# A change to a kernel

A Trainium2 kernel in raw Bass. Each change is traced through the code before it is run; then its result is given, and at the end why.

## The inputs

From the reference program:

~~~python
D_MODEL = 2048
BATCH = 1
SEQ = 256
DEPTH = 2
CHUNK = 64
EPS = 1e-6
NEG = -1e30
CONV_K = 4
HD_A = 128
W_A = D_MODEL // 2
H_A = W_A // HD_A
LOOKBACK = 8
BAND = (LOOKBACK + 1) * CHUNK
REL_MAX = 256
H_B = 4
W_B = D_MODEL // 2
HD_B = W_B // H_B
FORGET_BIAS = 3.0
W_C = D_MODEL // 2
N_BLK_C = 8
BLK_C = W_C // N_BLK_C
C_RG = 8.0
HD_D = 128
W_D = D_MODEL // 2
H_D = W_D // HD_D
EV_SIZES = (W_A, W_A, W_A, W_A, W_B, W_B, W_B, W_B, W_B, 2 * H_B)
OD_SIZES = (W_C, W_C, W_D, W_D, W_D, W_D, H_D, H_D)
EV_IN = sum(EV_SIZES)
OD_IN = sum(OD_SIZES)
W_EV = W_A + W_B
W_OD = W_C + W_D
N_EVEN = (DEPTH + 1) // 2
N_ODD = DEPTH // 2
HEAD_DIM = 128
ROPE_THETA = 10000.0
NORM_EPS = 1e-6
A_HEADS = 8
A_WIDTH = A_HEADS * HEAD_DIM
DIL_CONFIGS = ((128, 1), (512, 4), (2048, 16))
B_HEADS = 4
B_VDIM = 2 * HEAD_DIM
B_WIDTH = B_HEADS * B_VDIM
Q_BLOCK = 128
C_HEADS = D_MODEL // HEAD_DIM
C_WIDTH = C_HEADS * HEAD_DIM
MOBA_BLOCK = 256
MOBA_TOPK = 3
MOBA_Q_CHUNK = 16
def setup_inputs(seed=0):
    out = dict(first_inputs(seed))
    for name, value in second_inputs(seed + 1).items():
        if name != "x":
            out[name + "_2"] = value
    return out
def setup_inputs(seed=0):
    import zlib
    import numpy as np
    out = dict(_drawn_inputs(seed))
    spreads = {}
    factors = {'ev_qn_gain': 8.0,
     'ev_kn_gain': 8.0,
     'ev_rel_bias': 4.407,
     'od_conv_c_b': 3.769,
     'od_gate_b': 5.857,
     'od_onorm': 3.052,
     'norm_ab_2': 5.453,
     'subln_ab_2': 8.0,
     'norm_c_2': 8.0,
     'final_norm_2': 2.839}
    for name, (base, spread) in spreads.items():
        noise = np.random.default_rng([zlib.crc32(name.encode()), seed]).standard_normal(out[name].shape)
        drawn = base * np.exp(spread * noise) if base else spread * noise
        out[name] = jnp.asarray(drawn.astype(out[name].dtype))
    for name, factor in factors.items():
        out[name] = (out[name] * factor).astype(out[name].dtype)
    return out
~~~

## The kernel

This version passes the check below. Parts that the changes do not touch are left out, as marked.

~~~python
from contextlib import ExitStack
import concourse.bass as bass
from concourse import mybir
import numpy as np
F32 = mybir.dt.float32
F32R = mybir.dt.float32r
ALU = mybir.AluOpType
ACT = mybir.ActivationFunctionType
AX = mybir.AxisListType.X
D = 2048
KT = 16
EPS = 1e-6
NEG = -1e30
NRAW = 3
# ... lines 15 to 21 left out
VEC = [("n0", 16), ("n1", 16), ("n2", 16), ("n3", 16), ("qg", 1), ("kg", 1), ("cw", 32), ("cb", 8),
       ("dw", 96), ("gb", 16), ("lam", 8), ("eps", 1),
# ... lines 24 to 60 left out
class Queue:
    def __init__(self, sem, us, ends):
        self.sem, self.n, self.items = sem, 0, []
        self.us, self.ends, self.clock = us, ends, 0.0
    def due(self, events):
        return max([self.clock] + [self.ends.get((s.name, v), 0.0) + 0.1 for s, v in events])
    def __call__(self, fn, *after, us=None):
        self.n += 1
        after = flat(after)
        self.clock = self.due(after) + (self.us if us is None else us)
        self.ends[self.sem.name, self.n] = self.clock
        self.items.append((fn, after, self.sem, 1))
        return (self.sem, self.n)
    def dma(self, fn, sem, count, *after, us=0.5):
        after = flat(after)
        self.clock = self.due(after) + us
        self.ends[sem.name, count] = self.clock + 2.0
        self.items.append((fn, after, sem, 16))
        return (sem, count)
    def last(self):
        return (self.sem, self.n)
    def emit(self, eng):
        seen = {}
        for fn, after, sem, by in self.items:
# ... lines 85 to 88 left out
            fn(eng).then_inc(sem, by)
# ... lines 90 to 104 left out
    def get(self):
        n = len(self.aps)
        for d in range(n):
            k = (self.i + d) % n
            if not self.busy[k]:
                self.i = k + 1
                self.busy[k] = True
                return k, self.aps[k], self.rel[k]
        raise RuntimeError("no buffer is free")
# ... lines 114 to 125 left out
def program(nc, I, out, layers=4):
    ctx = ExitStack()
    with ctx:
        def sb(name, cols, dt=F32, where=ctx):
            return where.enter_context(nc.sbuf_tensor(name, [128, cols], dt))
        def sem(name):
            return ctx.enter_context(nc.semaphore(name))
        X = sb("X", 2 * D)
        Y = sb("Y", 2 * D)
        XH = sb("XH", KT * 256, F32R)
        XL = sb("XL", KT * 256, F32R)
        RAW = [sb(f"RAW{i}", 2048) for i in range(NRAW)]
        WH = [sb(f"WH{i}", 1024, F32R) for i in range(NHL)]
# ... lines 139 to 141 left out
        VC = sb("VC", VW)
# ... lines 143 to 147 left out
        with ExitStack() as first:
            S1, S2, S3, S4 = (sb(f"S{i}", 2048, F32, first) for i in range(1, 5))
        YHB, YLB, YHA, YLA = (sb(n, 2048, F32R) for n in ("YHB", "YLB", "YHA", "YLA"))
        S = [S0, S1, S2, S3, S4, S5, S6]
        ACC = [ctx.enter_context(nc.psum_tensor(f"ACC{i}", [128, 512], F32)) for i in range(4)]
        PM = [ctx.enter_context(nc.psum_tensor(f"PM{i}", [128, 512], F32)) for i in range(4)]
        ends = {}
        PE, AC, DV, GP, SP = (Queue(sem(n), us, ends) for n, us in
                              (("s_pe", 0.5), ("s_act", 0.6), ("s_dve", 0.35), ("s_pool", 0.9), ("s_sp", 0.5)))
        s_c0, s_c1, s_dil = sem("s_c0"), sem("s_c1"), sem("s_dil")
        s_x = [sem(f"s_x{i}") for i in range(4)]
        s_raw = [sem(f"s_raw{i}") for i in range(NRAW)]
        s_bias = [sem(f"s_bias{i}") for i in range(2)]
        s_lam, s_tab = sem("s_lam"), sem("s_tab")
        s_gw = sem("s_gw")
        s_fin = sem("s_fin")
        s_out = sem("s_out")
        def con(name, a=0, b=None):
            o, w = COFF[name]
            return C[:, o + a:o + (w if b is None else b)]
        def vec(name, a=0, b=None):
            o, w = VOFF[name]
            return VC[:, o + a:o + (w if b is None else b)]
        def row(name, a=0, b=None):
            o, w = ROFF[name]
            return RB[:, o + a:o + (w if b is None else b)]
        def two(x):
            return x.rearrange("p (t c) -> p t c", t=2)
        ident, ones = con("ident"), con("ones")
        X3, Y3 = two(X[:, :]), two(Y[:, :])
# ... lines 178 to 182 left out
        def tok(i):
            return two(S[i][:, :])
        def feat(i):
            return S[i][:, :].rearrange("p (g c) -> p g c", g=8)
        banks = Ring([p[:, :] for p in PM])
        def everything():
            return [q.last() for q in (PE, AC, DV, GP)]
        small_at = [0]
        def small(n):
            a = small_at[0]
            small_at[0] += n
            assert small_at[0] <= 224
            return SM[:, a:a + n]
# ... lines 196 to 201 stand in the diff
            return SP.dma(lambda e: e.dma_start(X3[:, :, 512 * q:512 * q + 512],
                                                I["x"].rearrange("(t p) c -> p t c", p=128)[:, :, 512 * q:512 * q + 512]), s_x[q], 16, us=1.5)
        SP.dma(lambda e: e.dma_start(C[:, 0:n_id], I["const"][:, 0:n_id]), s_c0, 16)
        x_in = [load_x(0)]
        id_in = AC.dma(lambda e: e.dma_start(VC[:, :], I["vec"]), s_c0, 32)
        con_in = (s_c1, 32)
        loaded = [id_in, con_in]
        def load_rest():
            SP.dma(lambda e: e.dma_start(C[:, n_id:n_dil], I["const"][:, n_id:n_dil]), s_c1, 16, us=3.3)
            SP.dma(lambda e: e.dma_start(RB[:, :], I["row"].partition_broadcast(128)), s_c1, 32)
# ... lines 212 to 253 left out
        jobs, raws = [], []
        def job(w, c0, width, mode, evac, need=None, hooks=None, src=None, order=(0, 1, 2, 3)):
            j = len(jobs)
            jobs.append({"w": w.rearrange("(k p) n -> p k n", p=128), "c0": c0, "n": width, "mode": mode, "evac": evac,
                         "need": need, "hooks": hooks or {}, "src": src or (lambda kt: (XH3[:, kt, :], XL3[:, kt, :])), "done": 0})
            if width < 128:
                raws.append((j, 0, 16))
            else:
                raws.extend((j, 4 * r, 4) for r in order)
            return j
        def run_jobs():
            pieces = []
            for n, (j, k0, nk) in enumerate(raws):
                w = jobs[j]["n"]
                step_k = 2 if nk == 4 else 16
                for h in range(nk // step_k):
                    pieces.append((n, j, k0 + h * step_k, step_k, h * step_k * w))
            left = [sum(p[1] == j for p in pieces) for j in range(len(jobs))]
            raw_free = [()] * NRAW
            mm_done, ready, landed = {}, {}, {}
            def load(n):
                j, k0, nk = raws[n]
                J = jobs[j]
# ... lines 277 to 283 stand in the diff
                k = i % NHL
                src = RAW[n % NRAW][:, at:at + w]
# ... lines 286 to 292 stand in the diff
                    raw_free[n % NRAW] = (a, d)
                    if n + NRAW < len(raws):
                        load(n + NRAW)
            def products(i, acc, after):
                n, j, k0, nk, at = pieces[i]
                J = jobs[j]
                w = J["n"]
                k = i % NHL
                hi = WH[k][:, 0:nk * w].rearrange("p (k n) -> p k n", k=nk)
                lo = WL[k][:, 0:nk * w].rearrange("p (k n) -> p k n", k=nk)
                for kk in range(nk):
                    f, l = J["done"] == 0, J["done"] == KT - 1
                    J["done"] += 1
                    def go(e, kk=kk, f=f, l=l):
                        xh, xl = J["src"](k0 + kk)
                        if w < 128:
                            o = acc[0][0:w, 0:256]
                            e.matmul(o, hi[:, kk, :], xh, start=f, stop=False)
                            e.matmul(o, hi[:, kk, :], xl, start=False, stop=False)
                            m = e.matmul(o, lo[:, kk, :], xh, start=False, stop=l)
                        elif J["mode"] == "tok":
                            for t in range(2):
                                th, tl = xh[:, 128 * t:128 * t + 128], xl[:, 128 * t:128 * t + 128]
                                o = acc[t][:, 0:w]
                                e.matmul(o, th, hi[:, kk, :], start=f, stop=False)
                                e.matmul(o, th, lo[:, kk, :], start=False, stop=False)
                                m = e.matmul(o, tl, hi[:, kk, :], start=False, stop=l)
                        else:
                            for g in range(w // 128):
                                o = acc[g // 2][:, 256 * (g % 2):256 * (g % 2) + 256]
                                wh, wl = (x[:, kk, 128 * g:128 * g + 128] for x in (hi, lo))
                                e.matmul(o, wh, xh, start=f and g % 2 == 0, stop=False, skip_group_check=True)
                                e.matmul(o, wh, xl, start=False, stop=False, skip_group_check=True)
                                m = e.matmul(o, wl, xh, start=False, stop=l, skip_group_check=True)
                        return m
# ... lines 328 to 336 stand in the diff
            acc_free = [(), ()]
            for i, (n, j, k0, nk, at) in enumerate(pieces):
                J = jobs[j]
                acc = [ACC[2 * (j % 2)][:, :], ACC[2 * (j % 2) + 1][:, :]]
                number = J.get("at", 0)
                J["at"] = number + 1
                if number in J["hooks"]:
                    J["hooks"][number]()
                while done < min(i + (LOOK if i else 1) + 1, len(pieces)) and done < i + NHL:
                    split(done)
# ... lines 347 to 349 left out
                if not left[j]:
                    acc_free[j % 2] = flat([J["evac"](acc, mm_done[i])])
                step()
        unread = {}
        def squares_of_x(t, q, after):
            unread["x", q] = AC(lambda e: e.activation(SC[:, 512 * q:512 * q + 512], X3[:, t, 512 * q:512 * q + 512], ACT.Square,
                                                       accum_out=ssq[:, 4 * t + q:4 * t + q + 1]), after, unread.get(("x", q)))
            return unread["x", q]
        xT, rs = {}, {}
        def turn_x(layer, gain, b, after):
            yield after
            for q in (2 * b, 2 * b + 1):
                k, bank, free = banks.get()
                def go(e, q=q, bank=bank):
                    for kk in range(2):
                        for t in range(2):
                            m = e.transpose(bank[:, 256 * kk + 128 * t:256 * kk + 128 * t + 128],
                                            X3[:, t, 256 * q + 128 * kk:256 * q + 128 * kk + 128], ident)
                    return m
                p = PE(go, after, free, id_in)
                a = [AC(lambda e, n=n, bank=bank: e.activation(XH3[:, n, :], bank[:, 256 * (n % 2):256 * (n % 2) + 256], ACT.Copy,
                                                               scale=gain[:, n:n + 1]), p) for n in (2 * q, 2 * q + 1)]
                for n in (2 * q, 2 * q + 1):
                    d = DV(lambda e, n=n, bank=bank: e.scalar_tensor_tensor(XL3[:, n, :], bank[:, 256 * (n % 2):256 * (n % 2) + 256],
                                                                            gain[:, n:n + 1], XH3[:, n, :].bitcast(F32),
# ... lines 375 to 378 left out
        def rms(layer, after):
            a = DV(lambda e: e.tensor_reduce(tot, ssq.rearrange("p (t q) -> p t q", t=2), AX, ALU.add), after, rs.get(("used", layer)))
            b = AC(lambda e: e.activation(rstd, tot, ACT.Sqrt, bias=vec("eps"), scale=1.0 / D), a, id_in)
            rs[layer] = r = DV(lambda e: e.reciprocal(rstd, rstd), b)
            if layer < 4:
                at = ROWR if layer < 2 else S[5][:, 1024:1280]
                d = [DV(lambda e, t=t: e.tensor_scalar(at[:, 128 * t:128 * t + 128], ident, rstd[:, t:t + 1], None, ALU.mult),
                        r, rs.get(("used", layer))) for t in range(2)]
                tables = rs.get("tables", con_in)
# ... lines 388 to 390 left out
                if layer < 2:
                    rs["row", layer] = DV(lambda e: e.tensor_copy(at, bank[:, 0:256]), p)
                else:
                    rs["row", layer] = [DV(lambda e, n=n: e.tensor_tensor(con(n), con(n), bank[:, 0:256], ALU.mult), p, tables,
                                           rs.get(("used", layer))) for n in ("cos", "sin")]
                banks.put(k, rs["row", layer])
            yield
        def turn_y(half, q, dst, after):
            k, bank, free = banks.get()
            def go(e):
                for kk in range(2):
                    for t in range(2):
                        m = e.transpose(bank[:, 256 * kk + 128 * t:256 * kk + 128 * t + 128],
                                        Y3[:, t, 256 * q + 128 * kk:256 * q + 128 * kk + 128], ident)
# ... lines 405 to 409 left out
            a = AC(lambda e: e.activation(h, b2, ACT.Copy), p)
            d = DV(lambda e: e.tensor_tensor(l, b2, h.bitcast(F32), ALU.subtract), a)
            banks.put(k, a, d)
            for kt in (2 * q, 2 * q + 1):
                dst[kt] = [a, d]
        added, last_of = {}, {}
        def out_jobs(layer, w, turned, before, order=(2, 3, 0, 1)):
            def add_x(b):
                def evac(acc, done):
                    c = slice(512 * b, 512 * b + 512)
                    ev = []
                    for t in range(2):
# ... lines 422 to 427 stand in the diff
                        mix.insert(0, g)
                    if b == 3:
                        rs["used", layer + 1] = everything()
                        g = rms(layer + 1, [added[layer, t, q] for t in range(2) for q in range(4)])
                        last_of[layer, "rms"] = g
# ... lines 433 to 444 stand in the diff
        def start_hooks(layer, begin):
            def rest():
                drain(*[last_of[layer - 1, b] for b in range(4) if (layer - 1, b) in last_of])
            return {0: begin, 6: rest}
        def rms_known(layer):
            drain(*[g for g in [last_of.get((layer - 1, "rms"))] if g])
            return rs[layer]
        def copies(dst, layer, after=None):
            def evac(acc, done):
                r = rms_known(layer)
                a = AC(lambda e: e.activation(dst[:, 0, :], acc[0], ACT.Copy, scale=rstd[:, 0:1]), done, after, r)
                d = DV(lambda e: e.tensor_scalar(dst[:, 1, :], acc[1], rstd[:, 1:2], None, ALU.mult), done, after, r)
# ... lines 457 to 474 left out
        def turn_p(src, ready, prings):
            k, bank, free = banks.get()
            def go(e):
                for o, _, _ in BLK:
                    m = e.transpose(bank[:, o:o + 128], src[:, o:o + 128], ident)
# ... lines 480 to 482 left out
            a = AC(lambda e: e.activation(pT, bank[:, 0:384], ACT.Copy), p, pfree)
# ... lines 484 to 492 left out
        def softmax_head(q, kk, qscale, vs, dv, bias, ready, rings, cols, finish, after=(), note=None, h=0, direct=False):
# ... lines 494 to 496 left out
            turned = note is not None
# ... lines 498 to 500 left out
            else:
# ... lines 502 to 510 left out
                a = [AC(lambda e: e.activation(qk[:, 0:256], bank[:, 0:256], ACT.Copy, scale=qscale), p, qfree),
                     AC(lambda e: e.activation(qk[:, 256:512], bank[:, 256:512], ACT.Copy), p, qfree)]
# ... lines 513 to 516 left out
            def scores(e):
                if not turned:
# ... lines 519 to 527 left out
            if turned:
# ... lines 529 to 531 left out
            if turned:
                src, d = b2, p
            else:
                src = sc
                d = DV(lambda e: e.scalar_tensor_tensor(sc, b2[:, 0:384], sscale, bias_ap, ALU.mult, ALU.add), p, sfree, bias_ev)
                banks.put(k2, d)
            m0 = DV(lambda e: e.tensor_reduce(nm[:, 0:1], src[:, 0:128], AX, ALU.max, negate=True), d, after)
            m1 = DV(lambda e: e.tensor_reduce(nm[:, 1:2], src[:, 128:384], AX, ALU.max, negate=True), d)
            x0 = AC(lambda e: e.activation(sc[:, 0:128], src[:, 0:128], ACT.Exp, bias=nm[:, 0:1], accum_out=den[:, 0:1]), m0, m1, sfree)
            x1 = AC(lambda e: e.activation(sc[:, 128:384], src[:, 128:384], ACT.Exp, bias=nm[:, 1:2], accum_out=den[:, 1:2]), m1)
            if turned:
# ... lines 543 to 552 left out
        def silu_times(ydst, after, fring, layer, note):
            def evac(acc, done, func):
                ev, ends = [], []
                r = rms_known(layer)
                for t in range(2):
                    k, f, free = fring.get()
                    a = AC(lambda e, t=t, f=f: e.activation(f, acc[t], func, scale=rstd[:, t:t + 1]), done, free, r)
                    g = GP(lambda e, t=t, f=f: e.tensor_tensor(ydst[:, t, :], ydst[:, t, :], f, ALU.mult), a, after())
# ... lines 561 to 566 left out
        def turn_gated(half, b, turned, after):
            yield after
            for q in (4 * half + 2 * b, 4 * half + 2 * b + 1):
                turn_y(half, q, turned, after)
                yield
        def finish_first(done, has_gate, gate_ev, turned, pairs):
            for pair, need in pairs:
# ... lines 574 to 576 left out
                heads = everything()
                g = [(GP if t else DV)(lambda e, t=t, c=c: e.tensor_tensor(Y3[:, t, c], Y3[:, t, c], tok(0)[:, t, c], ALU.mult),
                                       heads, gate_ev(pair // 2)) for t in range(2)]
                yield g
                turn_y(0, pair, turned, (g, heads))
                yield
        L0 = {}
        def layer0():
            w_in, w_out = I["ev_w_in"], I["ev_w_out"]
            rings = head_rings([])
            qkr, scr, ptr = rings
            bring = Ring([S[6][:, 256 * i:256 * i + 256] for i in range(2)])
            fring = Ring([S[6][:, 768 + 512 * i:1280 + 512 * i] for i in range(2)])
            g8, nF = two(small(16)), two(small(8))
            lf, av = (two(small(8)) for _ in range(2))
            tmp8 = two(small(8))
            qks = small(1)
            ssA = [two(small(16)) for _ in range(2)]
            hc = [small(8) for _ in range(4)]
            ev, turned = {}, {}
            squares = []
            def first_x(b):
                if b < 4:
                    for _ in turn_x(0, vec("n0"), b, x_in[b]):
                        pass
                if b:
                    squares.extend(squares_of_x(t, b - 1, x_in[b - 1]) for t in range(2))
            def first_rms():
                last_of[-1, "rms"] = rms(0, squares)
                mix.append(last_of[-1, "rms"])
            def feat_evac(name, s, b):
                def evac(acc, done):
                    rms_known(0)
                    f = S[s][:, 1024 * b:1024 * b + 1024]
                    rw = ROWR.unsqueeze(1).broadcast_to([128, 2, 256])
                    ev[name, b] = [DV(lambda e, i=i: e.tensor_tensor(two(f[:, 512 * i:512 * i + 512]), two(acc[i]), rw, ALU.mult),
                                      done, rs["row", 0]) for i in range(2)]
                    return ev[name, b]
                return evac
            def tok_evac(name, s, b):
                def evac(acc, done):
# ... lines 618 to 622 left out
                    if name == "va" and b == 1:
# ... lines 624 to 626 left out
                        L0["first"] = finish_first(L0["done"], lambda b: ("za", b) in ev, lambda b: ev["za", b], turned,
# ... lines 628 to 631 left out
            def gif_evac(acc, done):
                L0["gif"] = few_rows(acc, done, 8, S[5][:, 0:256], ())
# ... lines 634 to 636 left out
            def gates():
                r = rms_known(0)
                yield L0["gif"]
                kb, b8, p = turn_rows(S[5][:, 0:256], 8, L0["gif"])
                ev["gif"] = [DV(lambda e, t=t: e.scalar_tensor_tensor(g8[:, t, :], b8[:, 8 * t:8 * t + 8], rstd[:, t:t + 1], row("ifb"),
# ... lines 642 to 646 left out
                a2 = AC(lambda e: e.activation(tmp8, tmp8, ACT.Exp, scale=-1.0), a1)
# ... lines 648 to 662 left out
            def mlstm(h):
                c = hc[h % 2]
                before = L0.get(("mlast", h - 2))
# ... lines 666 to 677 left out
                n0 = DV(lambda e: e.tensor_reduce(nM[:, 0:1], sc[:, 0:128], AX, ALU.max, negate=True), d0, before)
# ... lines 679 to 682 left out
                m0 = DV(lambda e: e.tensor_tensor(mt, nM, nF[:, :, h], ALU.add), n2, before)
# ... lines 684 to 694 left out
                e0 = DV(lambda e: e.scalar_tensor_tensor(P[:, 0:128], bank1[:, 0:128], 1.0 / 16, sc[:, 0:128], ALU.mult,
                                                         ALU.mult, accum_out=den[:, 0:1]), p2, x0, p, before)
# ... lines 697 to 711 left out
                for t in range(2):
                    o.append(DV(lambda e, t=t: e.tensor_scalar(Y3[:, t, 1024 + 256 * h:1280 + 256 * h], bank2[:, 256 * t:256 * t + 256],
# ... lines 714 to 717 left out
            def qk_evac(name, s, b, ss):
                def evac(acc, done):
                    r = rms_known(0)
                    dst = tok(s)[:, :, 512 * b:512 * b + 512]
                    o, free = [], []
                    for t in range(2):
                        d = DV(lambda e, t=t: e.tensor_scalar(dst[:, t, :], acc[t], rstd[:, t:t + 1], None, ALU.mult), done, r)
                        o.append(d)
                        free.append(d)
                        for h in range(4):
                            jk = S[6][:, 1792:1920]
                            unread["qk"] = AC(lambda e, t=t, h=h: e.activation(jk, dst[:, t, 128 * h:128 * h + 128], ACT.Square,
                                                                               accum_out=ss[:, t, 4 * b + h:4 * b + h + 1]),
                                              d, unread.get("qk"))
                            o.append(unread["qk"])
# ... lines 733 to 736 left out
            def attention():
                bias_ev = {}
                def load_bias(h):
                    k, b, free = bring.get()
                    src = bass.AP(I["ev_rel_bias"].tensor, 513 * h + 129, [[1, 128], [1, 256]])
                    t1 = GP.dma(lambda e: e.dma_start(b, src), s_bias[k], 16 * (h // 2 + 1), free)
                    bias_ev[h] = (k, b, GP(lambda e: e.memset(b[0:64, 0:64], NEG), t1))
                load_bias(0)
                load_bias(1)
                gq = DV(lambda e: e.scalar_tensor_tensor(qks, vec("qg"), 128.0 ** -0.5, vec("kg"), ALU.mult, ALU.mult), loaded)
                ready = {}
                for j, (name, s) in enumerate((("qa", 3), ("ka", 4))):
                    a = AC(lambda e, j=j: e.activation(ssA[j], ssA[j], ACT.Sqrt, bias=vec("eps"), scale=1.0 / 128),
                           ev[name, 0], ev[name, 1])
                    r = DV(lambda e, j=j: e.reciprocal(ssA[j], ssA[j]), a)
                    for b in range(2):
                        for t in range(2):
                            v = tok(s)[:, t, 512 * b:512 * b + 512].rearrange("p (h c) -> p h c", h=4)
                            m = ssA[j][:, t, 4 * b:4 * b + 4].unsqueeze(2).broadcast_to([128, 4, 128])
                            eng = DV if t else GP
                            ready[name, b, t] = eng(lambda e, v=v, m=m: e.tensor_tensor(v, v, m, ALU.mult), r, ev[name, b])
                yield
                def head(h):
                    cols = slice(128 * h, 128 * h + 128)
                    kb, bap, bev = bias_ev[h]
                    def finish(bank, den, after):
                        o = [AC(lambda e, t=t: e.activation(Y3[:, t, cols], bank[:, 128 * t:128 * t + 128], ACT.Copy,
                                                            scale=den[:, t:t + 1]), after) for t in range(2)]
# ... lines 765 to 779 left out
            def gate_b(name, b, func):
                y = Y3[:, :, 1024 + 512 * b:1536 + 512 * b]
                def note(ends):
                    ev[name, b] = ends
                    if name == "zb":
                        g = turn_gated(1, b, turned, ends)
# ... lines 786 to 791 left out
            def za_evac(b):
                def evac(acc, done):
                    r = rms_known(0)
                    d = tok(0)[:, :, 512 * b:512 * b + 512]
                    o = [AC(lambda e, t=t: e.activation(d[:, t, :], acc[t], ACT.Silu, scale=rstd[:, t:t + 1]), done, r,
# ... lines 797 to 827 left out
            out_jobs(0, w_out, Turned(turned, lambda: drain(L0["tb", 0], L0["tb", 1])),
                     {4: lambda: drain(L0["att"], L0["first"])})
        L1 = {}
        def layer1():
            w_in, w_out = I["od_w_in"], I["od_w_out"]
            small_at[0] = SM_BASE
            beta, gg, ntl, tot0, totl, tmp, absx, oss, bk, bk2 = (two(small(16)) for _ in range(10))
            sp4, nsp8, lt, lu, lm = (small(8) for _ in range(5))
            kn, rk, rq = gg, tmp, absx
            ev, turned = {}, {}
            QD, KD, VD, XC, AA, DX, ZD = range(7)
            TT, TN, XX, AT = (SC[:, 1024 * i:1024 * i + 1024] for i in range(4))
            OFF = S[DX][:, 0:512].rearrange("p (h c) -> p h c", h=4)
            PT = S[DX][:, 512:2048].rearrange("p (h c) -> p h c", h=4)
            at = {"xc": 0, "zc": 1024, "qd": 2048, "kd": 3072, "vd": 4096, "zd": 5120, "ab": 6144}
            cring = Ring([S[AA][:, 512 * i:512 * i + 512] for i in range(4)])
            rw = ROWR.unsqueeze(1).broadcast_to([128, 2, 256])
            def begin():
                L1["bar"] = everything()
                cring.rel = [L1["bar"]] * 4
            def convolve(acc, done, slot, b, weights, bias, name, after):
# ... lines 849 to 852 left out
                for i in range(2):
                    k, x, old = cring.get()
                    parts.append((i, k, x, DV(lambda e, i=i, x=x: e.tensor_tensor(two(x), two(acc[i]), rw, ALU.mult), done, old,
                                              rs["row", 1], L1["bar"])))
                def rest():
                    for i, k, x, m in parts:
                        last, group = {}, []
                        for g in range(2):
                            n = 4 * b + 2 * i + g
                            dst, w, src = feat(slot)[:, n, :], weights(n), x[:, 256 * g:256 * g + 256]
                            group.append((n, dst, w, src))
                            if bias is None:
                                last[n] = AC(lambda e, dst=dst, src=src, w=w: e.activation(dst, src, ACT.Copy, scale=w[:, 3:4]), m, L1["bar"])
# ... lines 866 to 926 left out
                b1 = DV(lambda e: e.scalar_tensor_tensor(lu, lam, -1.0, lam, ALU.mult, ALU.max), loaded, L1["bar"])
# ... lines 928 to 931 left out
                b3 = DV(lambda e: e.tensor_scalar(lm, lu, 1.0, None, ALU.add), b2_, L1["bar"])
# ... lines 933 to 951 left out
                is0 = DV(lambda e: e.tensor_scalar(nsp8, lm, 0.0, None, ALU.is_equal), b5, L1["bar"])
# ... lines 953 to 1005 left out
            def norms(half):
# ... lines 1007 to 1010 left out
                bar = [everything(), L1["bar"]]
                sqs, rows = [], []
                for j, h in enumerate(heads):
                    for m, slot in enumerate((QD, KD)):
                        sq = S[ZD][:, 512 * j + 256 * m:512 * j + 256 * m + 256]
                        f = feat(slot)[:, h, :]
                        sqs.append(GP(lambda e, sq=sq, f=f: e.tensor_tensor(sq, f, f, ALU.mult), ev["qd" if m == 0 else "kd", h], bar))
                yield sqs
                k, bank, free = banks.get()
                def sums(e):
                    for n in range(8):
                        o = 4 * (n % 2) + n // 2
                        x = e.matmul(bank[0:8, 0:256], vec("sel", 7 - o, 15 - o), S[ZD][:, 256 * n:256 * n + 256], start=n == 0, stop=n == 7)
                    return x
                L1["sums", half] = p = PE(sums, sqs, free, loaded)
                at = S[ZD][:, 0:256]
# ... lines 1027 to 1034 left out
                s0 = AC(lambda e: e.activation(rq[:, :, hs], st[:, :, 0:4], ACT.Sqrt, bias=vec("eps")), p, bar, ev["dec"])
                s1 = AC(lambda e: e.activation(kn[:, :, hs], st[:, :, 4:8], ACT.Sqrt, bias=vec("eps")), p, bar, ev["dec"])
# ... lines 1037 to 1039 left out
                r1 = DV(lambda e: e.reciprocal(rk[:, :, hs], kn[:, :, hs]), s1, bar)
                r2 = DV(lambda e: e.tensor_tensor(bk[:, :, hs], beta[:, :, hs], rk[:, :, hs], ALU.mult), r1, bar)
                L1["r3", half] = [r0, DV(lambda e: e.tensor_tensor(bk2[:, :, hs], bk[:, :, hs], rk[:, :, hs], ALU.mult), r2, bar)]
            def delta_half(half):
                heads = range(4 * half, 4 * half + 4)
                hs = slice(4 * half, 4 * half + 4)
                bar = [everything(), L1["bar"], ev["dec"]]
                r3 = L1["r3", half]
                G = [x[:, 384 * i:384 * i + 384] for x in (XX, TN) for i in range(2)]
                diag = {(j, t): DV(lambda e, j=j, t=t, h=h: e.tensor_scalar(TT[:, 256 * j + 128 * t:256 * j + 128 * t + 128], ident,
                                                                            totl[:, t, h:h + 1], None, ALU.mult), bar)
                        for j, h in enumerate(heads) for t in range(2)}
                made = {}
                def products_of(j, h):
# ... lines 1054 to 1059 left out
                    c0 = DV(lambda e: e.tensor_tensor(g[:, 0:128], b0[:, 0:128], mu, ALU.add), p0, bar, gf)
                    c2 = DV(lambda e: e.tensor_tensor(g[:, 256:384], b0[:, 128:256], mu, ALU.add), p0)
                    x1 = AC(lambda e: e.activation(g[:, 128:256], b0[:, 128:256], ACT.Exp, bias=tot0[:, 0, h:h + 1]), c2, c0, gf)
                    x0 = AC(lambda e: e.activation(g[:, 0:128], g[:, 0:128], ACT.Exp, bias=ntl[:, 0, h:h + 1]), c0)
                    x2 = AC(lambda e: e.activation(g[:, 256:384], g[:, 256:384], ACT.Exp, bias=ntl[:, 1, h:h + 1]), c2)
                    banks.put(k0, c0, c2, x1)
# ... lines 1066 to 1093 left out
                AM = S[KD][:, 1024 * half:1024 * half + 1024]
# ... lines 1095 to 1100 left out
                z = [GP(lambda e, x=x: e.memset(x, 0.0), allmade) for x in (TT, TN)]
                quad = [slice(32 * i, 32 * i + 32) for i in range(4)]
                a = [AC(lambda e, c=c: e.activation(A32T[c], three(AT)[c, :, c], ACT.Copy), allmade) for c in quad]
                yield a
                d = DV(lambda e: e.transpose(XX[:, 256:512], XX[:, 0:256]), a, allmade)
                d = DV(lambda e: e.tensor_tensor(A32, A32, vec("low16").unsqueeze(1).broadcast_to([128, 8, 32]), ALU.mult), d)
                d = DV(lambda e: e.tensor_tensor(A16, A32[:, :, 0:16], A32[:, :, 16:32], ALU.add), d)
                d = DV(lambda e: e.tensor_copy(R16, vec("eye16").unsqueeze(1).broadcast_to([128, 8, 16])), d)
                for j in range(15):
                    w = slice(0, j + 1)
                    d = DV(lambda e, j=j, w=w: e.stream_shuffle(T16[:, :, w], R16[:, :, w], [j] * 16 + [16 + j] * 16), d, us=0.28)
                    d = DV(lambda e, j=j, w=w: e.tensor_tensor(U16[:, :, w], A16[:, :, j:j + 1].broadcast_to([128, 8, j + 1]), T16[:, :, w], ALU.mult), d, us=0.22)
                    d = DV(lambda e, j=j, w=w: e.tensor_tensor(R16[:, :, w], R16[:, :, w], U16[:, :, w], ALU.subtract), d, us=0.22)
# ... lines 1114 to 1116 left out
                own = vec("own16").rearrange("p (h c) -> p h c", h=2).unsqueeze(1).broadcast_to([128, 8, 2, 16])
                d = DV(lambda e: e.tensor_tensor(x32, R16.unsqueeze(2).broadcast_to([128, 8, 2, 16]), own, ALU.mult), d)
                d2 = DV(lambda e: e.transpose(XX[:, 256:512], XX[:, 0:256]), d)
                tn = [[AC(lambda e, c=c: e.activation(three(TN)[c, :, c], A32T[c], ACT.Copy), d, z) for c in quad]] * 2
# ... lines 1121 to 1123 left out
                for level in range(4, 7):
                    am = GP(lambda e, level=level: e.tensor_tensor(three(AM), three(AT), tree(level), ALU.mult), am_free, allmade, us=2.3)
                    yield am, tn
                    xs, ps = [], []
                    for u in range(2):
# ... lines 1129 to 1136 left out
                        xs.append(AC(lambda e, u=u, bank=bank: e.activation(XX[:, 512 * u:512 * u + 512], bank, ACT.Copy), p, tt, tn))
# ... lines 1138 to 1160 left out
                UU = S[QD][:, 1024 * half:1024 * half + 1024]
                dead = PE.last()
                o_ev = []
                def solve(j, h):
                    vt, v = S[VD][:, 256 * h:256 * h + 256], ev["vt", h]
# ... lines 1166 to 1189 left out
                    for t in range(2):
                        y = Y3[:, t, 1024 + 128 * h:1152 + 128 * h]
                        d = DV(lambda e, t=t, y=y: e.tensor_scalar(y, b4[:, 128 * t:128 * t + 128], rq[:, t, h:h + 1], None, ALU.mult), p4, L1["bar"])
# ... lines 1193 to 1201 left out
                a = AC(lambda e: e.activation(oss[:, :, hs], oss[:, :, hs], ACT.Sqrt, bias=vec("eps"), scale=1.0 / 128), o_ev)
# ... lines 1203 to 1205 left out
            def gate_half(half, ready):
                while ("zd", half) not in ev:
                    yield
                for q in (4 + 2 * half, 5 + 2 * half):
                    g = []
                    for h in (2 * q - 8, 2 * q - 7):
                        for t in range(2):
                            y, z = Y3[:, t, 1024 + 128 * h:1152 + 128 * h], tok(ZD)[:, t, 128 * h:128 * h + 128]
# ... lines 1214 to 1216 left out
                    turn_y(1, q, turned, g)
                    yield
            def turn_v(half):
                for h in range(4 * half, 4 * half + 4):
# ... lines 1221 to 1229 left out
                    ev["vt", h] = [AC(lambda e, t=t, h=h, bank=bank: e.activation(feat(VD)[:, h, 128 * t:128 * t + 128], bank[:, 128 * t:128 * t + 128],
                                                                                  ACT.Copy, scale=kn[:, t, h:h + 1]), p, L1["r3", half])
                                   for t in range(2)]
                    banks.put(k, ev["vt", h])
            def zd_evac(b):
                def evac(acc, done):
# ... lines 1236 to 1238 left out
                    gain = row("onorm").unsqueeze(1).broadcast_to([128, 4, 128])
                    a = [AC(lambda e, t=t: e.activation(d[:, t, :], acc[t], ACT.Silu, scale=rstd[:, t:t + 1]), done, L1["bar"], L1["sums", 1], r)
                         for t in range(2)]
                    ev["zd", b] = [GP(lambda e, x=d[:, t, :].rearrange("p (h c) -> p h c", h=4): e.tensor_tensor(x, x, gain, ALU.mult), a[t])
# ... lines 1243 to 1245 left out
            def zc_evac(b):
                def evac(acc, done):
                    drain(L1["lru"])
                    o = []
                    for i in range(2):
                        n = 4 * b + 2 * i
                        z = S[AA][:, 256 * n:256 * n + 512]
                        y = Y3[:, b, 512 * i:512 * i + 512]
                        m = DV(lambda e, z=z, i=i: e.tensor_tensor(two(z), two(acc[i]), rw, ALU.mult), done, ev["h", n], ev["h", n + 1])
                        a = AC(lambda e, z=z: e.activation(z, z, ACT.Silu), m)
                        g = GP(lambda e, z=z, y=y: e.tensor_tensor(y, y, z, ALU.mult), a, ev["h", n], ev["h", n + 1])
                        h, l = YHA[:, 256 * n:256 * n + 512], YLA[:, 256 * n:256 * n + 512]
                        a = AC(lambda e, h=h, y=y: e.activation(h, y, ACT.Copy), g)
                        d = DV(lambda e, h=h, l=l, y=y: e.tensor_tensor(l, y, h.bitcast(F32), ALU.subtract), a)
                        turned[n] = turned[n + 1] = [a, d]
# ... lines 1261 to 1281 left out
            out_jobs(1, w_out, turned, {4: lambda: drain(L1["gated", 0]), 6: finish_delta}, (0, 1, 2, 3))
        def attention_layer(layer, w_in, w_out, groups):
            L = {}
            small_at[0] = SM_BASE
            hc = [small(8) for _ in range(3)]
            lamc = small(4)
            ss = two(small(8))
            ev, turned, done_heads = {}, {}, []
            t2r = Ring([S[6][:, 512 * i:512 * i + 512] for i in range(2)])
            fring = Ring([S[6][:, 1024 + 512 * i:1536 + 512 * i] for i in range(2)])
            def begin():
                L["bar"] = bar = everything()
                t2r.rel, fring.rel = [bar] * 2, [bar] * 2
                L["rings"] = head_rings(bar)
                if layer == 2:
                    L["dil"] = GP.dma(lambda e: e.dma_start(con("dilated"), I["const"][:, n_dil:n_dil + 384]), s_dil, 16, bar)
                    lam = S[5][:, 0:512]
                    ld = GP.dma(lambda e: e.dma_start(lam, I["lam_ab_2"].partition_broadcast(128)), s_lam, 16, bar)
                    def lam_of():
                        for _ in range(4):
                            yield ld
                        u = [DV(lambda e, j=j: e.tensor_tensor_reduce(S[5][:, 512 + 128 * j:640 + 128 * j], lam[:, 256 * j:256 * j + 128],
                                                                      lam[:, 256 * j + 128:256 * j + 256], 1.0, 0.0, ALU.mult, ALU.add,
                                                                      lamc[:, j:j + 1]), ld, bar) for j in range(2)]
# ... lines 1306 to 1310 left out
            def rope_evac(name, n, s, b):
                def evac(acc, done):
# ... lines 1313 to 1315 left out
                    for i in range(2):
                        ps, dst = two(acc[i]), feat(s)[:, 4 * b + 2 * i:4 * b + 2 * i + 2, :]
# ... lines 1318 to 1320 left out
                        lo, hi = slice(0, 64), slice(64, 128)
                        a = DV(lambda e, dst=dst, ps=ps: e.tensor_tensor(dst, ps, cos, ALU.mult), done, L["bar"], rs["row", layer])
                        c = [DV(lambda e, t2=t2, ps=ps, x=x, y=y: e.tensor_tensor(t2[x], ps[y], sin[y], ALU.mult), done, free,
                                rs["row", layer]) for x, y in ((lo, hi), (hi, lo))]
                        g = GP(lambda e, dst=dst, t2=t2: e.tensor_tensor(dst, dst, t2, ALU.add), a, c)
# ... lines 1326 to 1331 left out
            def v_evac(n, s, b, kind):
                def evac(acc, done):
                    if "lam_of" in L:
                        drain(L["lam_of"])
                    ev["v", n, b] = copies(tok(s)[:, :, 512 * b:512 * b + 512], layer, (L["bar"], L.get("lam")))(acc, done)
                    if b == 1:
# ... lines 1338 to 1341 left out
                        if n:
                            L["first"] = finish_first(done_heads, lambda b: ("z", b) in ev, lambda b: ev["z", b], turned,
# ... lines 1344 to 1347 left out
            def plain(n, kind):
                s, y0 = 3 * n, groups[n]["y"]
                mask = (con(kind), L["dil"] if kind == "dilated" else con_in)
                def head(h):
                    cols = slice(128 * h, 128 * h + 128)
                    def finish(bank, den, after):
                        o = [AC(lambda e, t=t: e.activation(Y3[:, t, y0 + 128 * h:y0 + 128 * h + 128], bank[:, 128 * t:128 * t + 128],
                                                            ACT.Copy, scale=den[:, t:t + 1]), after, L["bar"]) for t in range(2)]
# ... lines 1356 to 1362 left out
            def diff(n):
                s, y0 = 3 * n, groups[n]["y"]
                def head(i):
# ... lines 1366 to 1368 left out
                    def finish(bank, den, after):
                        y = [Y3[:, t, y0 + 256 * h:y0 + 256 * h + 256] for t in range(2)]
                        if m == 0:
                            o = [AC(lambda e, t=t: e.activation(y[t], bank[:, 256 * t:256 * t + 256], ACT.Copy, scale=den[:, t:t + 1]),
                                    after, L["bar"]) for t in range(2)]
                        else:
# ... lines 1375 to 1377 left out
                            L["sq", h] = [AC(lambda e, t=t: e.activation(S[6][:, 1024 + 256 * t:1280 + 256 * t], y[t], ACT.Square,
                                                                         accum_out=ss[:, t, h:h + 1]),
                                             o[t], L["bar"], L.get(("sq", h - 1))) for t in range(2)]
# ... lines 1381 to 1387 left out
                a = AC(lambda e: e.activation(ss, ss, ACT.Sqrt, bias=vec("eps"), scale=1.0 / 256), [L["sq", h] for h in range(4)])
                r = DV(lambda e: e.reciprocal(ss, ss), a)
                r = DV(lambda e: e.tensor_scalar(ss, ss, 1.0 - (0.8 - 0.6), None, ALU.mult), r)
                for h in range(4):
                    for t in range(2):
                        y = Y3[:, t, y0 + 256 * h:y0 + 256 * h + 256]
# ... lines 1394 to 1397 left out
            def gate_evac(b):
                y = Y3[:, :, 1024 + 512 * b:1536 + 512 * b]
                def note(ends):
                    L["tb", b] = turn_gated(1, b, turned, ends)
# ... lines 1402 to 1406 left out
            def store_evac(b):
                def evac(acc, done):
                    r = rms_known(layer)
                    drain(L["g", 0])
                    L.setdefault("group0", everything())
                    if layer == 2 and b == 0:
                        rs["tables"] = SP.dma(lambda e: e.dma_start(C[:, n_cos:n_dil], I["const"][:, n_cos:n_dil]), s_tab, 16, L["rotated"])
                    d = tok(0)[:, :, 512 * b:512 * b + 512]
                    ev["z", b] = [AC(lambda e, t=t: e.activation(d[:, t, :], acc[t], ACT.Silu, scale=rstd[:, t:t + 1]), done, L["group0"], r)
# ... lines 1416 to 1419 left out
                for j, name in enumerate("qk"):
                    for b in range(2):
                        first = (n, j, b) == (0, 0, 0)
                        job(w_in, g[name] + 512 * b, 512, "feat", rope_evac(name, n, 3 * n + j, b), (lambda kt: xT[layer, kt]) if first else None,
                            start_hooks(layer, begin) if first else None)
                for b in range(2):
                    job(w_in, g["v"] + 512 * b, 512, "tok", v_evac(n, 3 * n + 2, b, g["kind"]))
            for b in range(2):
                job(w_in, groups[1]["z"] + 512 * b, 512, "tok", store_evac(b))
            for b in range(2):
# ... lines 1430 to 1436 stand in the diff
            layer1()
        if layers > 2:
            attention_layer(2, I["w_in_ab_2"], I["w_out_ab_2"],
                            [{"q": 3072, "k": 4096, "v": 5120, "z": 7168, "y": 1024, "kind": "diff"},
                             {"q": 0, "k": 1024, "v": 2048, "z": 6144, "y": 0, "kind": "dilated"}])
        if layers > 3:
            attention_layer(3, I["w_in_c_2"], I["w_out_c_2"],
                            [{"q": 1024, "k": 3072, "v": 5120, "z": 7168, "y": 1024, "kind": "causal"},
                             {"q": 0, "k": 2048, "v": 4096, "z": 6144, "y": 0, "kind": "causal"}])
        run_jobs()
        drain(*mix)
# ... lines 1448 to 1458 stand in the diff
        block = ctx.enter_context(nc.Block())
        @block.sync
        def _(e):
            SP.emit(e)
            e.wait_ge(*end)
        @block.tensor
        def _(e):
            PE.emit(e)
        @block.scalar
        def _(e):
# ... lines 1469 to 1473 left out
        def _(e):
            GP.emit(e)
BIG = ["ev_w_in", "ev_w_out", "od_w_in", "od_w_out", "w_in_ab_2", "w_out_ab_2", "w_in_c_2", "w_out_c_2"]
def arrange(a):
# ... lines 1478 to 1484 left out
    parts = {
# ... lines 1486 to 1491 left out
        "eps": _np.full((128, 1), EPS, _np.float32),
# ... lines 1493 to 1496 left out
    m["vec"] = _np.ascontiguousarray(_np.concatenate([parts[n] for n, _ in VEC], axis=1))
# ... lines 1498 to 1503 left out
    m["final_norm_2"] = _np.ascontiguousarray(a["final_norm_2"])
# ... lines 1505 to 1521 left out
~~~

## The check

Each version is built for the chip and then run in the instruction-level simulator with its race detector on. The run must end, and the outputs must be finite and agree with the reference within bounds. A version can fail by a data race, a semaphore race, a deadlock, NaN or inf, wrong values, a read of memory that it has not written, or a refusal by the build. The simulator fills memory that was never written with NaN and refuses most reads of bytes that still belong to an earlier tile.

## Change 1, to the kernel above

~~~diff
--- before.py
+++ after.py
@@ -196,6 +196,7 @@
         ssq = small(8)
         tot = small(2)
         rstd = small(2)
+        unused = small(1)
         SM_BASE = small_at[0]
         n_id, n_cos, n_dil = COFF["flip"][0], COFF["cos"][0], COFF["dilated"][0]
         def load_x(q):
@@ -277,7 +278,12 @@
                 k = n % NRAW
                 dst = RAW[k][:, 0:nk * J["n"]].rearrange("p (k n) -> p k n", k=nk)
                 src = J["w"][:, k0:k0 + nk, J["c0"]:J["c0"] + J["n"]]
-                landed[n] = SP.dma(lambda e: e.dma_start(dst, src), s_raw[k], 16 * (n // NRAW + 1), raw_free[k], us=2.9)
+                landed[n] = SP.dma(lambda e: e.dma_start(dst, src), s_raw[k], 16 * (n // NRAW + 1 + (k == 0)), raw_free[k], us=2.9)
+            def first_load(h):
+                J = jobs[raws[0][0]]
+                dst = RAW[0][:, 1024 * h:1024 * h + 1024].rearrange("p (k n) -> p k n", k=2)
+                src = J["w"][:, 2 * h:2 * h + 2, J["c0"]:J["c0"] + 512]
+                landed[0, h] = landed[0] = SP.dma(lambda e: e.dma_start(dst, src), s_raw[0], 16 * (h + 1), us=1.5)
             def split(i):
                 n, j, k0, nk, at = pieces[i]
                 w = nk * jobs[j]["n"]
@@ -286,7 +292,7 @@
                 hi, lo = WH[k][:, 0:w], WL[k][:, 0:w]
                 hif = hi.bitcast(F32)
                 free = mm_done.get(i - NHL)
-                a = AC(lambda e: e.activation(hi, src, ACT.Copy), landed[n], free, us=0.95)
+                a = AC(lambda e: e.activation(hi, src, ACT.Copy), landed.get((n, i), landed[n]), free, us=0.95)
                 d = DV(lambda e: e.tensor_tensor(lo, src, hif, ALU.subtract), a, free, us=1.14)
                 ready[i] = (a, d)
                 if i + 1 == len(pieces) or pieces[i + 1][0] != n:
@@ -328,9 +334,11 @@
                     mm_done[i] = PE(go, ready[i], after, J["need"](k0 + kk) if J["need"] else None, us=0.16 if w < 128 else 1.3)
                     if MID and kk + 1 < nk and w >= 128:
                         step()
-            load(0)
-            x_in.extend(load_x(q) for q in range(1, 4))
+            first_load(0)
+            first_load(1)
+            x_in.append(load_x(1))
             load(1)
+            x_in.extend(load_x(q) for q in range(2, 4))
             load_rest()
             load(2)
             done = 0
@@ -422,6 +430,10 @@
                         d = DV(lambda e, t=t: e.tensor_tensor(X3[:, t, c], acc[t], X3[:, t, c], ALU.add), done)
                         ev.append(d)
                         added[layer, t, b] = squares_of_x(t, b, d)
+                    if layer == 3:
+                        for t in range(2):
+                            last_of["gained", b, t] = (DV if b == 3 else GP)(
+                                lambda e, t=t: e.tensor_tensor(Y3[:, t, c], X3[:, t, c], S[0][:, c], ALU.mult), ev[t], last_of["gain"], last_of["turned"])
                     if layer < 3:
                         g = turn_x(layer + 1, vec(f"n{layer + 1}"), b, ev)
                         last_of[layer, b] = g
@@ -433,12 +445,14 @@
                         mix.append(g)
                     return ev
                 return evac
+            def root_ahead():
+                unread["root"] = AC(lambda e: e.activation(unused, vec("eps"), ACT.Sqrt), id_in, unread.get("root"))
             def src(kt):
                 return YH8[kt // 8][:, kt % 8, :], YL8[kt // 8][:, kt % 8, :]
             made = []
             for b in range(4):
                 made.append(job(w, 512 * b, 512, "tok", add_x(b), lambda kt: turned[kt] if kt in turned else 1 / 0,
-                                before if b == 0 else {}, src, order))
+                                before if b == 0 else {0: root_ahead} if b == 3 else {}, src, order))
             at = len(raws) - 16
             b0, b1 = raws[at:at + 4], raws[at + 4:at + 8]
             raws[at:at + 8] = [r for pair in zip(b0, b1) for r in pair]
@@ -1430,7 +1444,9 @@
                 job(w_in, groups[0]["z"] + 512 * b, 512, "tok", gate_evac(b))
             def before_second():
                 drain(L["g", 1], L["first"])
-                last_of["slot0"] = everything()
+                if layer == 3:
+                    last_of["turned"] = free = everything()
+                    last_of["gain"] = GP.dma(lambda e: e.dma_start(S[0][:, :], I["final_norm_2"].partition_broadcast(128)), s_fin, 16, free)
             out_jobs(layer, w_out, Turned(turned, lambda: drain(L["tb", 0], L["tb", 1])), {4: before_second})
         layer0()
         if layers > 1:
@@ -1448,11 +1464,10 @@
         bar = everything()
         o3 = out.rearrange("(t p) c -> p t c", p=128)
         if layers == 4:
-            gain = GP.dma(lambda e: e.dma_start(S[0][:, :], I["final_norm_2"].partition_broadcast(128)), s_fin, 16, last_of["slot0"])
             for q in range(4):
                 c = slice(512 * q, 512 * q + 512)
-                d = [DV(lambda e, t=t, c=c: e.scalar_tensor_tensor(Y3[:, t, c], X3[:, t, c], rstd[:, t:t + 1], S[0][:, c], ALU.mult, ALU.mult),
-                        rs[4], gain, bar) for t in range(2)]
+                d = [DV(lambda e, c=c: e.tensor_scalar(Y3[:, 0, c], Y3[:, 0, c], rstd[:, 0:1], None, ALU.mult), rs[4], last_of["gained", q, 0]),
+                     AC(lambda e, c=c: e.activation(Y3[:, 1, c], Y3[:, 1, c], ACT.Copy, scale=rstd[:, 1:2]), rs[4], last_of["gained", q, 1])]
                 end = SP.dma(lambda e, c=c: e.dma_start(o3[:, :, c], Y3[:, :, c]), s_out, 16 * (q + 1), d)
         else:
             end = SP.dma(lambda e: e.dma_start(o3, X3), s_out, 16, bar)
~~~

### Trace

1. Hunks in order.
 - `unused = small(1)`: one more column of SM before `SM_BASE`.
 - `load`: count on `s_raw[k]` becomes `16 * (n // NRAW + 1 + (k == 0))`. New `first_load(h)` writes half of RAW[0], counts 16 and 32 on `s_raw[0]`.
 - `split`: waits on `landed.get((n, i), landed[n])`.
 - Start-up: `first_load(0)`, `first_load(1)`, x piece 1, `load(1)`, x pieces 2 and 3.
 - `add_x`, layer 3: Y3 = X3 * S[0], on GP or DV.
 - `root_ahead`: a Sqrt into `unused`, as hook 0 of out job b = 3.
 - `before_second`: the gain DMA into S[0] on `s_fin` moves here.
 - Tail: scales Y3 in place by `rstd` on DV and AC; `bar` and the old gain DMA leave.

2. `small(1)`. The prefix is 8 + 2 + 2 + 1 = 13 columns. The largest printed user, layer 1, adds 10 * 16 + 5 * 8 = 200, so 213 against `assert small_at[0] <= 224`. The assertion holds on the printed allocations.

3. Shapes and slots of the first load. With width 512 and four k tiles, `pieces` gives (n=0, k0, 2, at 0) as i = 0 and (n=0, k0+2, 2, at 1024) as i = 1. `first_load(h)` writes `RAW[0][:, 1024 * h:1024 * h + 1024]` from k tiles 2h and 2h+1. Keys `(0, 0)` and `(0, 1)` match `(n, i)`. The first job's call is left out; a 512-wide job starting at k0 = 0 fits these lines. Bytes and source agree.

4. Counts on `s_raw[0]`. Halves: 16, 32. n = 3: 16 * (1 + 1 + 1) = 48. n = 6: 64. On `s_raw[1]`, n = 1 gives 16 and n = 4 gives 32. Totals are consistent. `load(3)` is queued after piece 1 is split and waits on `raw_free[0]`, which follows the wait for 32, so it cannot overtake the halves.

5. Does 16 on `s_raw[0]` mean that the first half has landed? Both halves are issued as `SP.dma(..., s_raw[0], 16 * (h + 1), us=1.5)` with an empty `after`. They therefore go out back to back, and nothing makes the second wait for the first. Each adds up to 16 through its own engine completions. `split(0)` waits `landed[0, 0]`, which is (`s_raw[0]`, 16).
 The Trainium skill's DMA page says that a DMA's increments come from up to 16 SDMA engines finishing independently, and that two DMAs in flight on one semaphore let a wait for the first be met by early completions of the second. Example: 12 engines of half 0 plus 4 of half 1 give 16 while four engines' rows of half 0 are missing. On HWDGE, any remainder 16 − k of the second DMA would also be posted at once.

6. Does being on one queue close this? The same page says that completion is not FIFO per issuing engine, and that a later descriptor's completion does not show an earlier one's write finished. The SP queue orders the issue of the two halves, not their completion. No other wait stands on the path: `free = mm_done.get(0 - NHL)` is None for piece 0, and `landed.get((n, i), ...)` selects 16 rather than 32. AC's read of RAW[0][:, 0:1024] rests on that wait alone. The suspicion stays open: different increments can meet this wait.

7. Comparison within the kernel. `s_c0` has two DMAs, but `id_in` is the full 32; `s_c1` is likewise waited at 32 through `con_in`. `s_x` has one semaphore per x piece. `s_out` is waited only at its last count. In the earlier `load`, each reuse of `s_raw[k]` waited on `raw_free[k]`, after readers of the previous landing. So the intermediate wait of 16 with a second DMA outstanding is new.

8. Gain and Y3 in layer 3. `before_second` is hook 4 of out job 0. With order (2, 3, 0, 1), its pieces 0 to 3 have used k tiles 8 to 15, so the transposes of Y3's second half are queued. `drain(L["g", 1], L["first"])` queues the first half's. `everything()` then takes the last of PE, AC, DV and GP. The gain DMA waits on it, and every `gained` write waits on `last_of["gain"]` and `last_of["turned"]`. The transposes' reads of Y3 and the gates' reads of S[0] are thus ordered before the overwrites. Evacuation of b = 0 follows hook 4 of the same job, so both names exist.

9. X3 in `gained`. It waits `ev[t]`, the DV add. `squares_of_x` on AC only reads X3 beside it. GP operands are all SBUF: Y3, X3, S[0]. The lambda captures `c` from its own `evac` call, so the column slice stays right.

10. Tail. DV scales Y3[:, 0, c] after `rs[4]` and `gained[q, 0]`; AC scales Y3[:, 1, c] after `rs[4]` and `gained[q, 1]`. These cover each writer and `rstd`. Dropping `bar` loses nothing printed: older Y3 readers precede `gained`. The store waits on both entries of `d`. The product X * gain * rstd has the same factors as before.

11. `root_ahead`. It reads `vec("eps")` after `id_in`, the full 32, and writes a column that no one else reads; repeats are ordered by `unread.get("root")`. It closes.

12. Weighing. The layer-3 rewrite is ordered throughout. The remaining fault is the wait for 16 on `s_raw[0]` while two unordered DMAs both increment it. It is in the program on every schedule and lies at the first weight split, ahead of everything else. Stale RAW bytes would be its consequence, but the ambiguous wait itself is what a race detector would name first. The forecast is a semaphore race; the doubt is whether the detector takes DMAs of one queue as completing in order.

Verdict before the run: it fails with a semaphore race (chance of passing: 22 in 100).

### Result

The version failed with a semaphore race.

~~~text
SemaphoreRace: Activation (I-14002) waits for semaphore $112 s_raw0 >= 16, which can be met by SP (I-54) (incremented it to 16) and also by SP (I-55) (incremented it to 32): on hardware the wait may pass after either.
~~~

## Trying a fix

Steps 5 and 6 found this fault: `I-54` and `I-55` are likely the two `first_load` halves, which raise `s_raw0` to 16 and 32 unordered. The first half needs its own semaphore; waiting for 32 would give up the early split.

~~~diff
--- before.py
+++ after.py
@@ -161,4 +161,5 @@
         s_lam, s_tab = sem("s_lam"), sem("s_tab")
         s_gw = sem("s_gw")
+        s_half = sem("s_half")
         s_fin = sem("s_fin")
         s_out = sem("s_out")
@@ -279,10 +280,10 @@
                 dst = RAW[k][:, 0:nk * J["n"]].rearrange("p (k n) -> p k n", k=nk)
                 src = J["w"][:, k0:k0 + nk, J["c0"]:J["c0"] + J["n"]]
-                landed[n] = SP.dma(lambda e: e.dma_start(dst, src), s_raw[k], 16 * (n // NRAW + 1 + (k == 0)), raw_free[k], us=2.9)
+                landed[n] = SP.dma(lambda e: e.dma_start(dst, src), s_raw[k], 16 * (n // NRAW + 1), raw_free[k], us=2.9)
             def first_load(h):
                 J = jobs[raws[0][0]]
                 dst = RAW[0][:, 1024 * h:1024 * h + 1024].rearrange("p (k n) -> p k n", k=2)
                 src = J["w"][:, 2 * h:2 * h + 2, J["c0"]:J["c0"] + 512]
-                landed[0, h] = landed[0] = SP.dma(lambda e: e.dma_start(dst, src), s_raw[0], 16 * (h + 1), us=1.5)
+                landed[0, h] = landed[0] = SP.dma(lambda e: e.dma_start(dst, src), s_raw[0] if h else s_half, 16, us=1.5)
             def split(i):
                 n, j, k0, nk, at = pieces[i]
~~~

Piece 0 waits for 16 on `s_half`, which one DMA raises; piece 1 waits for 16 on `s_raw[0]`. The load n = 3 raises that to 32 only after `raw_free[0]`, behind both splits, so its count closes without the extra 16. One more semaphore is used. The remaining risk is a second fault in the layer 3 gain or the tail, hidden until now; the printed waits there look complete. Chance of passing: 88 in 100.

The patched version passed the check.

The run confirms that a separate `s_half`, with counts restored to `16 * (n // NRAW + 1)`, removes the reported race; the patched version was not run on a chip. It cures the fault and adds no wait: piece 0 may still start before the second half lands. It uses one more semaphore and gives up no part of the change. In change 1 the two `first_load` calls are the only printed lines that raise `s_raw[0]` to 16 and to 32, so `I-54` and `I-55` are the two halves. No run tested the layer 3 and tail hunks alone.

## Why change 1 failed

The deciding rule is from the Trainium skill's DMA page: a DMA's 16 is posted in parts by engines that finish independently, so an intermediate count shared by two DMAs in flight does not tell which has landed. Before the change, `raw_free[k]` held each reuse of a semaphore behind the readers of the previous landing.

A chip could be harmed too. The page reports stale partitions measured on trn2 from this sharing; here Activation could convert weights in `RAW[0][:, 0:1024]` that had not landed. No run of this kernel on a chip is shown.

The trace in hindsight. The trace's forecast was right. Steps 4 to 6 decided it, and they hold: the counts, the empty `after`, and the skill page on engine completions. The result settles the doubt left in step 12 for this wait: the detector does not take the two halves' increments of `s_raw[0]` as ordered by their being on one queue.

Step 7's contrast holds too: `s_x = [sem(f"s_x{i}") for i in range(4)]` gives each x piece its own semaphore. Step 1 is loose where it says that `bar` leaves: the wait on it in the `layers == 4` branch leaves, and `bar = everything()` stays for the `else` branch.

Step 3 leaned on the first job's call, which is left out, and said so. Steps 8 to 11 found no second fault; the repair leaves those lines unchanged, and the patched version passed the simulator check.

To carry over. When one load is split into two DMAs so that its first part can be used early, check that the wait for the first part is on a semaphore which the second DMA does not increment. The two may share one only if the second DMA's increments are ordered after that wait, or after the increments that the wait counts.
